# Lookahead for loading and splitting weight pieces in the item runner of a retention/conformer decoder layer

A Trainium2 kernel in Tile, reviewed for correctness before it was run.

## The reference

~~~python
import jax, jax.numpy as jnp
from jax import lax
import numpy as np
D_MODEL = 1024
BATCH = 1
SEQ = 512
DEPTH = 1
DEC_BATCH = 8
DEC_SEQ = 1
PAST_LEN = 4096
PAGE_SIZE = 128
N_RET_HEADS = 4
RET_DK = 256
RET_DV = 512
RET_QK = N_RET_HEADS * RET_DK
RET_V = N_RET_HEADS * RET_DV
CHUNK = 128
ROPE_BASE = 10000.0
CONV_CH = D_MODEL
CONV_WIDTH = 31
CONV_STATE = CONV_WIDTH - 1
D_FF = -(-(8 * D_MODEL) // (3 * 256)) * 256
EPS = 1e-6
SPLITS = [RET_QK, RET_QK, RET_V, RET_V, CONV_CH, CONV_CH, D_MODEL, D_MODEL]
D_IN = sum(SPLITS)
SPLIT_IDX = [int(v) for v in np.cumsum(SPLITS)[:-1]]
kernel_name = "retention_conformer_parallel_decoder_step"
def rms_norm(x, g):
    xf = x.astype(jnp.float32)
    out = xf * lax.rsqrt(jnp.mean(xf * xf, axis=-1, keepdims=True) + EPS)
    return (out * g.astype(jnp.float32)).astype(x.dtype)
def layer_norm(x, g, b):
    xf = x.astype(jnp.float32)
    mu = jnp.mean(xf, axis=-1, keepdims=True)
    var = jnp.mean(jnp.square(xf - mu), axis=-1, keepdims=True)
    out = (xf - mu) * lax.rsqrt(var + EPS)
    return (out * g.astype(jnp.float32) + b.astype(jnp.float32)).astype(x.dtype)
def rotary(t, pos):
    inv_freq = ROPE_BASE ** (-jnp.arange(0, RET_DK, 2, dtype=jnp.float32) / RET_DK)
    ang = pos[:, None] * inv_freq[None, :]
    cos = jnp.cos(ang)[None, :, None, :]
    sin = jnp.sin(ang)[None, :, None, :]
    t1, t2 = jnp.split(t, 2, axis=-1)
    return jnp.concatenate([t1 * cos - t2 * sin, t2 * cos + t1 * sin], axis=-1)
def retention_log_gamma():
    return jnp.log(1.0 - jnp.exp(jnp.linspace(jnp.log(1.0 / 32.0), jnp.log(1.0 / 512.0), N_RET_HEADS)))
def retention_chunk(q, k, v, s0, log_gamma):
    L = q.shape[2]
    idx = jnp.arange(L, dtype=jnp.float32)
    diff = idx[:, None] - idx[None, :]
    decay = jnp.where(diff >= 0, jnp.exp(log_gamma[:, None, None] * jnp.maximum(diff, 0.0)), 0.0)
    scores = jnp.einsum('bhid,bhjd->bhij', q, k) * decay[None]
    y = jnp.einsum('bhij,bhjv->bhiv', scores, v)
    cross_decay = jnp.exp(log_gamma[:, None] * (idx + 1.0))[None, :, :, None]
    y = y + jnp.einsum('bhid,bhdv->bhiv', q, s0) * cross_decay
    k_dec = k * jnp.exp(log_gamma[:, None] * (L - 1.0 - idx))[None, :, :, None]
    s_new = jnp.exp(log_gamma * L)[None, :, None, None] * s0 + jnp.einsum('bhjd,bhjv->bhdv', k_dec, v)
    return y, s_new
def retention_seq(q, k, v, s0, log_gamma):
    B, H, L, _ = q.shape
    if L <= CHUNK:
        return retention_chunk(q, k, v, s0, log_gamma)
    nc = L // CHUNK
    def split(t):
        return t.reshape(B, H, nc, CHUNK, t.shape[-1]).transpose(2, 0, 1, 3, 4)
    def step(s, xs):
        qc, kc, vc = xs
        y, s = retention_chunk(qc, kc, vc, s, log_gamma)
        return s, y
    s_fin, ys = lax.scan(step, s0, (split(q), split(k), split(v)))
    y = ys.transpose(1, 2, 0, 3, 4).reshape(B, H, L, ys.shape[-1])
    return y, s_fin
def mixer_sublayer(h, pos, conv_prev, ret_prev, w_in, conv_w, conv_b, conv_ln_g, conv_ln_b,
                   w_conv_out, ret_gn_g, w_ret_out, w_out):
    B, L, _ = h.shape
    z = h @ w_in
    q, k, v, g, u, a, gr, gc = jnp.split(z, SPLIT_IDX, axis=-1)
    qf = rotary(q.astype(jnp.float32).reshape(B, L, N_RET_HEADS, RET_DK), pos) * (RET_DK ** -0.5)
    kf = rotary(k.astype(jnp.float32).reshape(B, L, N_RET_HEADS, RET_DK), pos)
    vf = v.astype(jnp.float32).reshape(B, L, N_RET_HEADS, RET_DV)
    y, ret_new = retention_seq(qf.transpose(0, 2, 1, 3), kf.transpose(0, 2, 1, 3),
                               vf.transpose(0, 2, 1, 3), ret_prev.astype(jnp.float32),
                               retention_log_gamma())
    mu = jnp.mean(y, axis=-1, keepdims=True)
    var = jnp.mean(jnp.square(y - mu), axis=-1, keepdims=True)
    y = ((y - mu) * lax.rsqrt(var + EPS)).transpose(0, 2, 1, 3).reshape(B, L, RET_V)
    y = y * ret_gn_g.astype(jnp.float32)
    ret_out = (jax.nn.silu(g.astype(jnp.float32)) * y).astype(h.dtype) @ w_ret_out
    glu = u * jax.nn.sigmoid(a)
    full = jnp.concatenate([conv_prev.astype(glu.dtype), glu], axis=1)
    conv = lax.conv_general_dilated(full, conv_w[:, None, :].astype(glu.dtype), window_strides=(1,),
                                    padding='VALID', dimension_numbers=('NWC', 'WIO', 'NWC'),
                                    feature_group_count=CONV_CH) + conv_b
    conv_out = jax.nn.silu(layer_norm(conv, conv_ln_g, conv_ln_b)) @ w_conv_out
    conv_new = full[:, -CONV_STATE:, :]
    merged = jax.nn.sigmoid(gr) * ret_out + jax.nn.sigmoid(gc) * conv_out
    return merged @ w_out, conv_new, ret_new
def swiglu(h, w_gate, w_up, w_down):
    return (jax.nn.silu(h @ w_gate) * (h @ w_up)) @ w_down
def decoder_layer(x, c, pos, conv_prev, ret_prev, w_in, w_ada, b_ada, g_pre1, g_post1, g_pre2, g_post2,
                  conv_w, conv_b, conv_ln_g, conv_ln_b, w_conv_out, ret_gn_g, w_ret_out, w_out,
                  w_ffn_gate, w_ffn_up, w_ffn_down):
    mod = jax.nn.silu(c) @ w_ada + b_ada
    sh1, sc1, gt1, sh2, sc2, gt2 = [m[:, None, :] for m in jnp.split(mod, 6, axis=-1)]
    h = rms_norm(x, g_pre1) * (1.0 + sc1) + sh1
    mix, conv_new, ret_new = mixer_sublayer(h, pos, conv_prev, ret_prev, w_in, conv_w, conv_b,
                                            conv_ln_g, conv_ln_b, w_conv_out, ret_gn_g, w_ret_out, w_out)
    x = x + gt1 * rms_norm(mix, g_post1)
    h = rms_norm(x, g_pre2) * (1.0 + sc2) + sh2
    x = x + gt2 * rms_norm(swiglu(h, w_ffn_gate, w_ffn_up, w_ffn_down), g_post2)
    return x, conv_new, ret_new
def setup_inputs(seed: int = 0) -> dict:
    key = jax.random.key(seed)
    ks = jax.random.split(key, 32)
    f32 = jnp.float32
    def nrm(k, shape, scale):
        return jax.random.normal(k, shape, f32) * scale
    def gain(k, shape):
        return 1.0 + 0.01 * jax.random.normal(k, shape, f32)
    return {
        "x_prompt": nrm(ks[0], (BATCH, SEQ, D_MODEL), 1.0),
        "x_sample": nrm(ks[1], (DEC_BATCH, DEC_SEQ, D_MODEL), 1.0),
        "c_prompt": nrm(ks[2], (BATCH, D_MODEL), 1.0),
        "c_sample": nrm(ks[3], (DEC_BATCH, D_MODEL), 1.0),
        "state_ret": nrm(ks[4], (DEPTH, DEC_BATCH, N_RET_HEADS, RET_DK, RET_DV), 4.0),
        "state_conv": nrm(ks[5], (DEPTH, DEC_BATCH, CONV_STATE, CONV_CH), 0.5),
        "w_in": nrm(ks[6], (DEPTH, D_MODEL, D_IN), D_MODEL ** -0.5),
        "w_ada": nrm(ks[7], (DEPTH, D_MODEL, 6 * D_MODEL), 0.5 * D_MODEL ** -0.5),
        "b_ada": nrm(ks[8], (DEPTH, 6 * D_MODEL), 0.02),
        "g_pre1": gain(ks[9], (DEPTH, D_MODEL)),
        "g_post1": gain(ks[10], (DEPTH, D_MODEL)),
        "g_pre2": gain(ks[11], (DEPTH, D_MODEL)),
        "g_post2": gain(ks[12], (DEPTH, D_MODEL)),
        "conv_w": nrm(ks[13], (DEPTH, CONV_WIDTH, CONV_CH), CONV_WIDTH ** -0.5),
        "conv_b": nrm(ks[14], (DEPTH, CONV_CH), 0.02),
        "conv_ln_g": gain(ks[15], (DEPTH, CONV_CH)),
        "conv_ln_b": nrm(ks[16], (DEPTH, CONV_CH), 0.02),
        "w_conv_out": nrm(ks[17], (DEPTH, CONV_CH, D_MODEL), CONV_CH ** -0.5),
        "ret_gn_g": gain(ks[18], (DEPTH, RET_V)),
        "w_ret_out": nrm(ks[19], (DEPTH, RET_V, D_MODEL), RET_V ** -0.5),
        "w_out": nrm(ks[20], (DEPTH, D_MODEL, D_MODEL), D_MODEL ** -0.5),
        "w_ffn_gate": nrm(ks[21], (DEPTH, D_MODEL, D_FF), D_MODEL ** -0.5),
        "w_ffn_up": nrm(ks[22], (DEPTH, D_MODEL, D_FF), D_MODEL ** -0.5),
        "w_ffn_down": nrm(ks[23], (DEPTH, D_FF, D_MODEL), D_FF ** -0.5),
    }
def reference(x_prompt, x_sample, c_prompt, c_sample, state_ret, state_conv, w_in, w_ada, b_ada,
              g_pre1, g_post1, g_pre2, g_post2, conv_w, conv_b, conv_ln_g, conv_ln_b, w_conv_out,
              ret_gn_g, w_ret_out, w_out, w_ffn_gate, w_ffn_up, w_ffn_down):
    pos_p = jnp.arange(SEQ, dtype=jnp.float32)
    pos_s = PAST_LEN + jnp.arange(DEC_SEQ, dtype=jnp.float32)
    xp, xs = x_prompt, x_sample
    ret_p_list, ret_s_list, conv_p_list, conv_s_list = [], [], [], []
    for l in range(DEPTH):
        layer_w = (w_in[l], w_ada[l], b_ada[l], g_pre1[l], g_post1[l], g_pre2[l], g_post2[l],
                   conv_w[l], conv_b[l], conv_ln_g[l], conv_ln_b[l], w_conv_out[l], ret_gn_g[l],
                   w_ret_out[l], w_out[l], w_ffn_gate[l], w_ffn_up[l], w_ffn_down[l])
        conv0 = jnp.zeros((BATCH, CONV_STATE, CONV_CH), xp.dtype)
        ret0 = jnp.zeros((BATCH, N_RET_HEADS, RET_DK, RET_DV), jnp.float32)
        xp, conv_p, ret_p = decoder_layer(xp, c_prompt, pos_p, conv0, ret0, *layer_w)
        xs, conv_s, ret_s = decoder_layer(xs, c_sample, pos_s, state_conv[l], state_ret[l], *layer_w)
        ret_p_list.append(ret_p.astype(x_prompt.dtype))
        ret_s_list.append(ret_s.astype(state_ret.dtype))
        conv_p_list.append(conv_p.astype(x_prompt.dtype))
        conv_s_list.append(conv_s.astype(state_conv.dtype))
    ret_state_prompt = jnp.stack(ret_p_list, axis=0)
    ret_state_sample = jnp.stack(ret_s_list, axis=0)
    conv_state_prompt = jnp.stack(conv_p_list, axis=0)
    conv_state_sample = jnp.stack(conv_s_list, axis=0)
    return (xp, xs, ret_state_prompt, ret_state_sample, conv_state_prompt, conv_state_sample)
_first_inputs = setup_inputs
def setup_inputs(seed=0):
    import zlib
    import numpy as np
    out = dict(_first_inputs(seed))
    spreads = {}
    factors = {'g_pre1': 5.347,
     'g_post1': 8.0,
     'g_pre2': 8.0,
     'g_post2': 8.0,
     'conv_b': 7.214,
     'conv_ln_g': 8.0,
     'conv_ln_b': 8.0,
     'ret_gn_g': 8.0}
    for name, (base, spread) in spreads.items():
        noise = np.random.default_rng([zlib.crc32(name.encode()), seed]).standard_normal(out[name].shape)
        drawn = base * np.exp(spread * noise) if base else spread * noise
        out[name] = __import__('jax').numpy.asarray(drawn.astype(out[name].dtype))
    for name, factor in factors.items():
        out[name] = (out[name] * factor).astype(out[name].dtype)
    return out
_narrow_inputs = setup_inputs
def setup_inputs(seed=0):
    out = dict(_narrow_inputs(seed))
    wider = {'g_post1': 5.51,
     'g_pre2': 6.82,
     'g_post2': 9.68,
     'conv_ln_g': 12.0,
     'conv_ln_b': 12.0,
     'ret_gn_g': 5.76}
    for name, times in wider.items():
        mean = out[name].mean()
        out[name] = (mean + times * (out[name] - mean)).astype(out[name].dtype)
    return out
_drawn_inputs = setup_inputs
def setup_inputs(seed=0):
    import zlib
    import numpy as np
    out = dict(_drawn_inputs(seed))
    spreads = {}
    factors = {}
    for name, (base, spread) in spreads.items():
        noise = np.random.default_rng([zlib.crc32(name.encode()), seed]).standard_normal(out[name].shape)
        drawn = base * np.exp(spread * noise) if base else spread * noise
        out[name] = __import__('jax').numpy.asarray(drawn.astype(out[name].dtype))
    for name, factor in factors.items():
        out[name] = (out[name] * factor).astype(out[name].dtype)
    return out
~~~

## The kernel before

This version read memory that it had not written, or went out of bounds:

~~~text
RuntimeError: Attempt to read data for sbuf tensor T4_1008_7373 (id: 800) accessed memory that's potentially conflicting with
  - T4_987_7228 (line 72, 
~~~

Parts that the change does not touch are left out, as marked.

~~~python
from collections import deque
import numpy as np
import concourse.bass as bass
import concourse.tile as tile
from concourse import mybir
F32 = mybir.dt.float32
F32R = mybir.dt.float32r
I32 = mybir.dt.int32
AF = mybir.ActivationFunctionType
ALU = mybir.AluOpType
AX = mybir.AxisListType
PSUM = bass.MemoryType.PSUM
DRAM = bass.MemoryType.DRAM
P = 128
D = 1024
KT = 8
L = 512
NB = 8
T = L + NB
HT = T // 2
NH = 4
DK = 256
DV = 512
CW = 31
CS = CW - 1
DFF = 2816
NF = DFF // P
PAST = 4096
EPS = 1e-6
MAGIC = float(0x5F3759DF)
T4_BUFS = 44
T2_BUFS = 7
V_PRE1, V_POST1, V_PRE2, V_POST2, V_CB, V_LNG, V_LNB = (8 * i for i in range(7))
V_GN = 56
V_BADA = 72
V_CW = 120
V_GDEC = 368
V_COLS = 384
C_ONE = 128
C_SEL = 256
C_COLS = 265
def log_gamma():
    f = np.float32
    return np.log(f(1.0) - np.exp(np.linspace(np.log(f(1.0 / 32.0)), np.log(f(1.0 / 512.0)), NH, dtype=f)))
LOG_GAMMA = log_gamma()
GAMMA = [float(np.exp(np.float32(v))) for v in LOG_GAMMA]
class Item:
    def __init__(self, pe, post=None, pieces=(), cost=0.0, pre=None):
        self.pe, self.post, self.pieces, self.cost, self.pre = pe, post, list(pieces), cost, pre
class Piece:
    def __init__(self, k, src, shape, split=True):
        self.k, self.src, self.shape, self.want_split = k, src, list(shape), split
        self.raw = self.hi = self.lo = None
    def load(self):
        self.raw = self.k.t4(self.shape)
        self.k.nc.sync.dma_start(self.raw, self.src)
    def split(self):
        if self.want_split:
            self.hi, self.lo = self.k.split(self.raw, self.shape, late=self.k.late_w)
            self.raw = None
class Ctx:
    def __init__(self, tc, pools):
        self.tc, self.nc = tc, tc.nc
        self.big, self.mid, self.small, self.acc, self.ps, self.dram = pools
        self.n = 0
        self.dve_t = 0.0
        self.pe_t = 0.0
        self.hq, self.lq = deque(), deque()
        self.late, self.late_w = [], []
    def _t(self, pool, shape, dt, tag):
        self.n += 1
        return pool.tile(list(shape), dt, tag=tag, name=f"{tag}_{self.n}")
    def t4(self, shape, dt=F32):
        return self._t(self.big, shape, dt, "T4")
    def t2(self, shape, dt=F32):
        return self._t(self.mid, shape, dt, "T2")
    def sm(self, shape, tag, dt=F32):
        return self._t(self.small, shape, dt, tag)
    def pacc(self):
        return self._t(self.acc, [P, 2, 512], F32, "acc")
    def pps(self):
        return self._t(self.ps, [P, 512], F32, "ps")
    def _n(self, ap):
        n = 1
        for s in ap.shape[1:]:
            n *= s
        return n
    def dve(self, ap, rate=0.96, extra=0.0):
        self.dve_t += self._n(ap) / rate + 75 + extra
    def tt(self, out, a, b, op):
        self.dve(out)
        self.nc.vector.tensor_tensor(out=out, in0=a, in1=b, op=op)
    def add(self, out, a, b):
        self.tt(out, a, b, ALU.add)
    def sub(self, out, a, b):
        self.tt(out, a, b, ALU.subtract)
    def mul(self, out, a, b):
        self.tt(out, a, b, ALU.mult)
    def stt(self, out, a, s, b, op0, op1):
        self.dve(out, extra=40)
        self.nc.vector.scalar_tensor_tensor(out=out, in0=a, scalar=s, in1=b, op0=op0, op1=op1)
    def ts(self, out, a, s1, s2, op0, op1=None):
        self.dve(out, rate=1.92, extra=60)
        if op1 is None:
            self.nc.vector.tensor_scalar(out, a, s1, None, op0=op0)
        else:
            self.nc.vector.tensor_scalar(out, a, s1, s2, op0=op0, op1=op1)
    def act(self, out, a, func, bias=None, scale=None):
        kw = {}
        if bias is not None:
            kw["bias"] = bias
        if scale is not None:
            kw["scale"] = scale
        self.nc.scalar.activation(out, a, func, **kw)
    def copy(self, out, a):
        self.nc.scalar.copy(out, a)
    def split(self, raw, shape, tiles=None, late=None):
        if tiles is None:
            tiles = (self.t4(shape, F32R), self.t4(shape, F32R))
        hi, lo = tiles
        self.copy(hi, raw)
        if late is None:
            late = self.late
        late.append(lambda: self.sub(lo, raw, hi.bitcast(F32)))
        return hi, lo
    def settle(self, q):
        while q:
            q.pop(0)()
    def rsqrt(self, m, alloc):
        i1 = alloc(I32)
        self.ts(i1, m.bitcast(I32), 1, None, ALU.logical_shift_right)
        y = alloc(F32)
        self.ts(y.bitcast(I32), i1, -1.0, MAGIC, ALU.mult, ALU.add)
        a = alloc(F32)
        for _ in range(3):
            self.mul(a, y, y)
            self.stt(a, a, -0.5, m, ALU.mult, ALU.mult)
            self.stt(y, a, 1.5, y, ALU.add, ALU.mult)
        return y
    def rsqrt_tasks(self, q, ps_ap, n, out):
        b = {}
        def f0():
            m = self.t2([P, n])
            self.ts(m, ps_ap, 1.0 / D, EPS, ALU.mult, ALU.add)
            i1 = self.t2([P, n], I32)
            self.ts(i1, m.bitcast(I32), 1, None, ALU.logical_shift_right)
            y = self.t2([P, n])
            self.ts(y.bitcast(I32), i1, -1.0, MAGIC, ALU.mult, ALU.add)
            b["m"], b["y"], b["a"] = m, y, self.t2([P, n])
        def it(last):
            def f():
                m, y, a = b["m"], b["y"], b["a"]
                self.mul(a, y, y)
                self.stt(a, a, -0.5, m, ALU.mult, ALU.mult)
                self.stt(y, a, 1.5, y, ALU.add, ALU.mult)
                if last:
                    out["r"] = y
            return f
        self.task(q, 800, f0)
        for i in range(3):
            self.task(q, 1100, it(i == 2))
    def mm(self, out, w, x, start, stop):
        self.nc.tensor.matmul(out, lhsT=w, rhs=x, start=start, stop=stop)
    def task(self, q, cost, fn, tag=None):
        q.append((cost, fn, tag))
    def flush(self, q, tag):
        while any(t[2] == tag for t in q):
            q.popleft()[1]()
    def background(self):
        while True:
            q = self.hq if self.hq else self.lq
            if not q or self.dve_t + (0 if q is self.hq else q[0][0]) > self.pe_t:
                return
            q.popleft()[1]()
            self.settle(self.late)
    def run(self, items, dma_ahead, split_ahead):
        pieces, first = [], {}
        for i, it in enumerate(items):
            for p in it.pieces:
                if p not in first:
                    first[p] = len(pieces)
                    pieces.append(p)
        loaded = done = 0
        for it in items:
            top = max([first[p] for p in it.pieces], default=-1) + 1
            top = max(top, done - split_ahead)
            while loaded < min(len(pieces), top + split_ahead + dma_ahead):
                pieces[loaded].load()
                loaded += 1
            while done < min(len(pieces), top + split_ahead):
                pieces[done].split()
                done += 1
            if it.pre:
                it.pre()
                self.settle(self.late)
            it.pe()
            self.pe_t += it.cost
            self.background()
            if it.post:
                self.dve_t = max(self.dve_t, self.pe_t)
                it.post()
            self.dve_t = max(self.dve_t, self.pe_t - 2000.0)
            if self.late and not self.late_w and self.lq:
                self.lq.popleft()[1]()
            self.settle(self.late_w)
            self.settle(self.late)
def layer_body(tc, ins, outs):
    nc = tc.nc
    with tc.tile_pool(name="big", bufs=T4_BUFS) as big, tc.tile_pool(name="mid", bufs=T2_BUFS) as mid, \
            tc.tile_pool(name="small", bufs=1) as small, \
            tc.tile_pool(name="acc", bufs=2, space=PSUM) as acc, \
            tc.tile_pool(name="ps", bufs=4, space=PSUM) as ps, \
            tc.tile_pool(name="dram", bufs=1, space=DRAM) as dram, tc.manual_schedule():
        emit(Ctx(tc, (big, mid, small, acc, ps, dram)), ins, outs)
def halves(ap2d):
    return ap2d.rearrange("p (a b) -> p a b", a=2)
def emit(k, ins, outs):
    nc = k.nc
    mul, add, sub = k.mul, k.add, k.sub
    vec = k.sm([P, V_COLS], "vec")
    cst = k.sm([P, C_COLS], "cst")
    cT = k.sm([P, KT, 9], "cT")
    nc.scalar.dma_start(cT, ins["cT"])
    nc.gpsimd.dma_start(vec, ins["vec"])
    nc.gpsimd.dma_start(cst, ins["cst"])
    ident = cst[:, 0:P]
    ones = cst[:, C_ONE:C_ONE + P]
    sel = cst[:18, C_SEL:C_SEL + 9]
    mod = k.sm([P, 48, 9], "mod")
    X = []
    for p in range(4):
        x = k.t4([P, 2, T])
        nc.sync.dma_start(x, ins["xT"][:, 2 * p:2 * p + 2, :])
        X.append(x)
    cs32 = k.sm([P, KT, 9], "cs32")
    k.act(cs32, cT, AF.Silu)
    cs = k.sm([P, KT, 18], "cs", F32R)
    k.copy(cs[:, :, 0:9].bitcast(F32R), cs32)
    sub(cs[:, :, 9:18], cs32, cs[:, :, 0:9].bitcast(F32))
    def ada_src(blk, i):
        return ins["w_ada"][blk, i]
    def ada_finish(blk, src, ncol):
        def pe():
            t = k.pps()
            pe.t = t
            for m in range(4):
                k.mm(t[:, m * 16:m * 16 + 9], src()[:ncol, m * P:(m + 1) * P],
                     sel if ncol == 18 else ident[:9, 0:9], True, True)
        def post():
            o = blk * 4
            add(mod[:, o:o + 4, :], pe.t.rearrange("p (a b) -> p a b", b=16)[:, 0:4, 0:9],
                vec[:, V_BADA + o:V_BADA + o + 4].unsqueeze(2).to_broadcast([P, 4, 9]))
        return Item(pe, post, cost=1800)
    def ada_item(blk, native=False):
        pcs = [Piece(k, ada_src(blk, i), [P, 2, 512], split=not native) for i in range(4)]
        box = {}
        def pe():
            t = k.pps()
            box["ps"] = t
            for kt in range(KT):
                pc, s = pcs[kt // 2], kt % 2
                if native:
                    k.mm(t[:9, :], cs32[:, kt, :], pc.raw[:, s, :], kt == 0, kt == KT - 1)
                else:
                    k.mm(t[:18, :], cs[:, kt, :], pc.hi[:, s, :], kt == 0, False)
                    k.mm(t[:18, :], cs[:, kt, :], pc.lo[:, s, :], False, kt == KT - 1)
        def post():
            e = k.t2([P, 512])
            n = 9 if native else 18
            k.copy(e[:n, :], box["ps"][:n, :])
            box["e"] = e
        a = Item(pe, post, pcs, 6900 if native else 3500)
        return [a, ada_finish(blk, lambda: box["e"], 9 if native else 18)]
    def fold(t, n, out=None):
        o = out if out is not None else k.t2([P, n])
        add(o, t[:, 0, :], t[:, 1, :])
        return o
    def rms_scale(ps_ap, n):
        m = k.t2([P, n])
        k.ts(m, ps_ap, 1.0 / D, EPS, ALU.mult, ALU.add)
        return k.rsqrt(m, lambda dt: k.t2([P, n], dt))
    box = {}
    def x_stats():
        sq = []
        for p in range(4):
            s = k.t4([P, 2, T])
            k.act(s, X[p], AF.Square)
            sq.append(s)
            if p % 2:
                add(sq[p - 1], sq[p - 1], sq[p])
        add(sq[0], sq[0], sq[2])
        box["sum"] = fold(sq[0], T)
    def col_sum_pe(src, dst, scale_cost=0):
        def pe():
            t = k.pacc()
            box[dst] = t
            for a in range(2):
                k.mm(t[:, a, :HT], ones, box[src][:, a * HT:(a + 1) * HT], True, True)
        return pe
    def x_stats_post():
        t = box["xs"]
        m = k.t2([P, T])
        k.ts(halves(m), t[:, :, :HT], 1.0 / D, EPS, ALU.mult, ALU.add)
        r = k.rsqrt(m, lambda dt: k.t2([P, T], dt))
        for p in range(4):
            mul(X[p], X[p], r.unsqueeze(1).to_broadcast([P, 2, T]))
    AM = k.sm([P, KT, 9], "AM")
    def scale_of(dst, gcol, mcol):
        g = vec[:, gcol:gcol + 8].unsqueeze(2).to_broadcast([P, KT, 9])
        k.stt(dst, mod[:, mcol:mcol + 8, :], 1.0, g, ALU.add, ALU.mult)
    H = []
    def make_h():
        scale_of(AM, V_PRE1, 8)
        for p in range(4):
            for s in range(2):
                kt = 2 * p + s
                xs = X[p][:, s, L:T]
                mul(xs, xs, AM[:, kt, 1:9])
                add(xs, xs, mod[:, kt, 1:9])
                if s == 0:
                    k.act(X[p][:, s, 0:L], X[p][:, s, 0:L], AF.Identity, bias=mod[:, kt, 0:1], scale=AM[:, kt, 0:1])
                else:
                    k.ts(X[p][:, s, 0:L], X[p][:, s, 0:L], AM[:, kt, 0:1], mod[:, kt, 0:1], ALU.mult, ALU.add)
            H.append(k.split(X[p], [P, 2, T]))
        X.clear()
    def xin(S, kt, a):
        hi, lo = S[kt // 2]
        c = slice(a * HT, (a + 1) * HT)
        return hi[:, kt % 2, c], lo[:, kt % 2, c]
    def gemm_pe(wsrc, n, S, holder, sides=(0, 1)):
        def pe():
            t = k.pacc()
            holder["t"] = t
            for kt in range(n):
                wh, wl = wsrc(kt)
                for a in sides:
                    xh, xl = xin(S, kt, a)
                    k.mm(t[:, a, :HT], wh, xh, kt == 0, False)
                    k.mm(t[:, a, :HT], wh, xl, False, False)
                for a in sides:
                    xh, _ = xin(S, kt, a)
                    k.mm(t[:, a, :HT], wl, xh, False, kt == n - 1)
        return pe
    def gemm(src, S, post, n=KT, sides=(0, 1), piece=None):
        pc = piece or Piece(k, src, [P, n, P])
        holder = {}
        pe = gemm_pe(lambda kt: (pc.hi[:, kt, :], pc.lo[:, kt, :]), n, S, holder, sides)
        return Item(pe, lambda: post(holder["t"]), [pc], n * 3 * 111 * len(sides))
    def win(col):
        return ins["w_in"][col]
    def pv(t):
        return t[:, :, :HT]
    items = []
    ada = {b: ada_item(b, native=True) for b in range(4)}
    ada2 = {b: ada_item(b, native=b >= 10) for b in range(4, 12)}
    order = []
    for b in (2, 3, 0, 1):
        order.append(ada[b][0])
        if len(order) == 1:
            order.append(Item(col_sum_pe("sum", "xs"), x_stats_post, cost=870, pre=None))
    seq = [ada[2][0], Item(col_sum_pe("sum", "xs"), x_stats_post, cost=870), ada[3][0], ada[2][1], ada[0][0],
           ada[3][1], ada[1][0], ada[0][1], ada[1][1]]
    x_stats()
    items += seq
    items.append(Item(make_h, None, cost=0))
    scv = k.sm([P, KT, NB], "scv")
    glu = {}
    conv = {}
    def conv_state():
        h2 = [k.t4([P, 15, KT, NB]) for _ in range(2)]
        for i in range(2):
            nc.gpsimd.dma_start(h2[i], ins["sconv"][:, 15 * i:15 * i + 15])
        w = vec[:, V_CW:V_CW + KT * CW].rearrange("p (k t) -> p t k", t=CW)
        red = k.sm([P, KT, NB], "cred")
        def go(i):
            def f():
                mul(h2[i], h2[i], w[:, 15 * i:15 * i + 15].unsqueeze(3).to_broadcast([P, 15, KT, NB]))
            return f
        def rd(i):
            def f():
                k.dve(h2[i])
                nc.vector.tensor_reduce(out=scv if i == 0 else red, in_=h2[i].rearrange("p t k b -> p k b t"),
                                        op=ALU.add, axis=AX.X)
                if i == 1:
                    add(scv, scv, red)
                    add(scv, scv, vec[:, V_CB:V_CB + 8].unsqueeze(2).to_broadcast([P, KT, NB]))
            return f
        for i in range(2):
            k.task(k.lq, 1100, go(i))
            k.task(k.lq, 1100, rd(i))
        nc.gpsimd.dma_start(outs["conv_s"][:, 0:CS - 1], ins["sconv"][:, 1:CS])
    def conv_pair(p):
        def wcol(s, sh):
            c = V_CW + (2 * p + s) * CW + CS - sh
            return vec[:, c:c + 1]
        def first():
            conv[p] = k.t4([P, 2, T])
            c, g = conv[p], glu[p]
# ... lines 399 to 402 left out
        def tap(sh):
# ... lines 404 to 409 left out
            return f
        k.task(k.lq, 1300, first)
        for sh in range(1, CW):
            k.task(k.lq, 1300, tap(sh), tag="conv" if sh == CW - 1 else None)
# ... lines 414 to 466 left out
    def head_rows(h):
        d = hd[h]
        def pe():
            t, u = k.pps(), k.pps()
            d["rows_ps"], d["qk_ps"] = t, u
            for i, nm in enumerate(("qraw", "kraw")):
                for dt in range(2):
                    nc.tensor.transpose(t[:NB, i * DK + dt * P:i * DK + (dt + 1) * P], d[nm][:, dt, L:T], ident)
# ... lines 475 to 589 left out
    def head_scores(h):
# ... lines 591 to 596 left out
        for jt in range(4):
            i0 = min(jt * P, L - 256)
            o = jt * P - i0
            def pe(jt=jt, i0=i0):
# ... lines 601 to 787 left out
    CO = []
# ... lines 789 to 852 left out
    def with_states(seq, limit, step=1):
        out = []
        start = ns[0]
        def state_item(i):
# ... lines 857 to 864 left out
            return Item(pe)
        for n, it in enumerate(seq):
            out.append(it)
            if n % step == 0 and ns[0] < limit:
# ... lines 869 to 883 left out
    MG = []
# ... lines 885 to 908 left out
    MX = {}
    XR = []
    run2 = {}
    GT = k.sm([P, KT, 9], "GT")
# ... lines 913 to 922 left out
    def proj_post(store, key, m, sides):
        def post(t):
            if m % 2 == 0 and m // 2 not in store:
                store[m // 2] = k.t4([P, 2, T])
            dst = store[m // 2][:, m % 2, :]
            if len(sides) == 2:
                k.copy(halves(dst), pv(t))
            else:
# ... lines 931 to 1016 left out
    ACT = {}
    NLAG = 5
    def ffn(f, sides, pcs):
        def post_g(t):
            g = k.t2([P, T])
            if len(sides) == 2:
                k.act(halves(g), pv(t), AF.Silu)
            else:
                k.act(side(g, sides[0]), t[:, sides[0], :HT], AF.Silu)
            box["sg"] = g
        def post_u(t):
# ... lines 1028 to 1031 left out
            g = box["sg"]
            if len(sides) == 2:
                mul(halves(g), pv(t), halves(g))
                k.split(g, None, (hi[:, s, :], lo[:, s, :]))
# ... lines 1036 to 1051 left out
    for f in range(NLAG):
# ... lines 1053 to 1055 left out
        items += its
    items += with_states([it for f in range(NLAG, NF) for it in ffn(f, (0, 1), fpc[f])], len(us))
    Y = {}
    def down(m, sides, pcs):
        holder = {}
        post = proj_post(Y, "y", m, sides)
        res = []
        for c, pc in enumerate(pcs):
            def pe(c=c, pc=pc):
                if c == 0:
                    holder["t"] = k.pacc()
                t = holder["t"]
                for i in range(pc.shape[1]):
# ... lines 1069 to 1073 left out
                    for a in sides:
                        k.mm(t[:, a, :HT], pc.lo[:, i, :], xin(ACT, kt, a)[0], False, kt == NF - 1)
            res.append(Item(pe, (lambda: post(holder["t"])) if c == len(pcs) - 1 else None, [pc],
                            pc.shape[1] * 3 * 111 * len(sides)))
        return res
    def down_pieces(m):
        return [Piece(k, ins["w_down"][m][:, 8 * i:min(NF, 8 * i + 8), :], [P, min(8, NF - 8 * i), P])
                for i in range(3)]
    def gains2():
# ... lines 1083 to 1104 left out
    k.run(items, 2, 2)
    while k.lq:
        k.lq.popleft()[1]()
_IN_ORDER = ["xT", "cT", "vec", "cst", "w_ada", "w_in", "rope", "decay", "sconv", "sret", "w_ret_out", "w_conv_out",
             "w_out", "w_gate", "w_up", "w_down"]
_OUT_SHAPES = {
# ... lines 1111 to 1171 left out
def kernel(**inputs):
# ... lines 1173 to 1177 left out
    ins = {n: nc.dram_tensor(n, v.shape, mybir.dt.from_np(v.dtype), kind="ExternalInput").ap()
           for n, v in arrays.items()}
    outs = {n: nc.dram_tensor(n, s, F32, kind="ExternalOutput").ap() for n, s in _OUT_SHAPES.items()}
# ... lines 1181 to 1185 left out
~~~

## The change

`run` walks a list of PE work items and, ahead of each, loads the weight pieces by DMA and splits them into F32R `hi` and `lo` halves, with the `lo` subtraction deferred through `late_w` until after the item's matmuls. The new version computes `tops`, for each item the position in `pieces` just behind its last piece, and widens the split window so that the next item's pieces are always covered as well. A four-piece item thus finds all its halves finished one item earlier. Where an item still has to split its own pieces, `late_w` is settled before its matmuls are issued.

~~~diff
--- before.py
+++ after.py
@@ -180,17 +180,22 @@
                 if p not in first:
                     first[p] = len(pieces)
                     pieces.append(p)
         loaded = done = 0
-        for it in items:
-            top = max([first[p] for p in it.pieces], default=-1) + 1
-            top = max(top, done - split_ahead)
-            while loaded < min(len(pieces), top + split_ahead + dma_ahead):
+        tops = [max([first[p] for p in it.pieces], default=-1) + 1 for it in items]
+        top = 0
+        for i, it in enumerate(items):
+            top = max(top, tops[i])
+            want = max(top + split_ahead, max(tops[i:i + 2]))
+            while loaded < min(len(pieces), want + dma_ahead):
                 pieces[loaded].load()
                 loaded += 1
-            while done < min(len(pieces), top + split_ahead):
+            fresh = done < tops[i]
+            while done < min(len(pieces), want):
                 pieces[done].split()
                 done += 1
+            if fresh:
+                self.settle(self.late_w)
             if it.pre:
                 it.pre()
                 self.settle(self.late)
             it.pe()
~~~

## The check

The check is the build for the chip, then a run in the instruction-level simulator with its race detector on. The run must end, and the outputs must be finite and agree with the reference within bounds. The ways it can end:

A. it passes
B. a data race: two accesses to the same memory (SBUF, PSUM or DRAM) that nothing orders, a PSUM bank conflict among them
C. a semaphore race: a wait that different increments can meet, or an increment or clear that is not ordered with a wait and can change what the wait sees
D. deadlock or hang: instructions wait on each other for ever, whether the build finds the cycle, the simulator stops, or the run times out
E. NaN or inf turns up in an output or on the way
F. wrong values: finite, but they differ from the reference by more than the check allows
G. a read of memory that was never written or still holds another tile's data, or an access out of bounds
H. the build refuses the kernel: no space, an operand or instruction that the hardware rules do not allow, or a check of the builder such as low-precision accumulation
I. the chip stops the program with an error

## The review, before the run

**Order of `lo` writes and reads (highest risk).**
- `Piece.split` writes `hi` at once. The write of `lo` is the lambda `self.sub(lo, raw, hi.bitcast(F32))` in `late_w`.
- Before the change, item i left `done = t + 2`. A following split `ada_item` needs t..t+3, so pieces t+2 and t+3 were split in its own trip and their `lo` was written only after `it.pe()`. The matmul on `pc.lo[:, s, :]` then read a slot that still carried an older tile. This matches the reported error.
- Now `want = max(top + split_ahead, max(tops[i:i + 2]))`, so `done >= tops[i+1]` when trip i ends. `self.settle(self.late_w)` at the end of that trip writes every `lo`.
- The next trip therefore starts with its pieces complete. A piece-less item in between does no harm, since it sees the following item itself.
- The first trip has `done = 0 < tops[0] = 4`, so `fresh` is true and the queue is settled before `pe`. Its pieces are native, so the queue is empty anyway.

**Other multi-piece items.** Each `down` item has one piece. A two-piece item fits within `split_ahead = 2`. Native ada items read only `raw`, which `load` writes, and `loaded >= done` always holds.

**The `late` queue.** It is settled after `pre`, inside `background` and at the end of each trip. `make_h` splits in `pe`, and `post_u` splits in `post`. Both are settled before the next item.

**T4 slots (least trusted).** There are 44 slots, and more pieces are now live one item earlier. The worst piece counts around a split ada item, with the previous item holding one piece, are as follows.
- Old, at the ada item: 12 `hi`/`lo` for six pieces, 4 raws waiting for their subtraction, 2 raws ahead. Total 18.
- New, at the ada item: 8 + 4 `hi`/`lo`, 2 raws waiting, 2 ahead. Total 16.
- New, at the item before it: 2 + 8 `hi`/`lo`, 2 raws waiting, 2 ahead. Total 14, against about 9 before.

The peak at the ada item falls, but the item before it gains five tiles. If that item is the last reader of a large operand such as the eight tiles of `H`, the sum could pass 44, and the build would report a deadlock if a write then needs a slot that only a later instruction on the same engine frees. Two split ada items placed back to back would need 22. `ada_item` returns its finish item too, and a finish in between brings this down to 12 and then 16. The placement of `ada2` is not shown, so this stays open. The old build fitted its 18, which leaves a margin in ordinary cases.

**Start of the kernel.** The new window gives `loaded` = 8, 10, 12, 14, against the old 8, 8, 12, 12. These are single raw tiles beside `X`, the squares and the two conv-state tiles, far under 44.

**Background tasks.** Moving subtractions one item earlier shifts `dve_t` by roughly 2.3 µs, so low-priority conv tasks may move by a task or two. Conv completion rests on the later `flush` of `lns`, which is queued behind the taps. T2 pressure from `rsqrt_tasks` (`m`, `y`, `a`) moves little against 7 slots.

**SBUF space.** 44 × 4160 + 7 × 2080 = 197,600 bytes. The Trainium skill's SBUF page leaves about 208 KiB usable per partition, so about 15 KB remains for small tiles. Those visible take under 7 KB, and the change adds none.

**Races and semaphores.** Every access goes through tile objects whose dependencies are tracked. The change reorders emission and adds no untracked access. The `lo` closure keeps its own reference to `raw`, so `self.raw = None` is harmless.

**PSUM.** Accumulation flags and bank use are unchanged. In the split ada, gemm and `down` groups `kt == 0` starts the group and the last `lo` matmul stops it.

**Numerics.** The arithmetic is identical. The reciprocal square root uses a bit-trick seed and three Newton steps, which is ample. The part of the program after the old stopping point was not simulated in the previous version, so some risk remains there.

Chances: A 0.64, B 0.03, C 0.01, D 0.12, E 0.02, F 0.07, G 0.07, H 0.03, I 0.01.

Forecast: A.

## The result

The version passed the check.

## Why

**What the earlier try decides.** The version before stopped on a read of `T4_1008_7373` whose bytes were "potentially conflicting with" `T4_987_7228`. The diff touches only `run`, and the new version passes, so the fault lay in the order in which `run` emits loads, splits and matmuls.

**The `lo` halves.** `Piece.split` emits the copy into `hi` at once. It queues the write of `lo` with `late.append(lambda: self.sub(lo, raw, hi.bitcast(F32)))` on `late_w`, which the old loop emptied only after `it.pe()`.

Say the item before a split four-piece `ada_item` ended with its top at t.
- Old: that trip left `done` at t+2. The ada trip split pieces t+2 to t+5, then its matmuls read `pc.lo[:, s, :]`. For t+2 and t+3 that `lo` had no writer yet.
- New: `want = max(top + split_ahead, max(tops[i:i + 2]))` lifts `done` to t+4 one trip earlier. `self.settle(self.late_w)` at that trip's end emits the subtractions still queued, so all four are emitted before the ada trip, and the tracked dependency orders matmul after subtraction.

An item without pieces in between does no harm. Its own entry in `tops` is 0, but it sees the next item's entry.

**The `fresh` guard.** After trip i, `done` is at least `tops[i+1]`, so `fresh` can be true only on trip 0. There `want` is 6, and the first sixteen pieces are native, so `late_w` is empty. In this program the wider window does the work. By the code, the guard alone would also give a right order, with the subtractions placed directly before the matmuls that need them (not run). Dropping both brings back the old loop.

**T4 slots.** The tag has 44 slots. Around a split ada item that follows two one-piece items, the piece tiles come to 16 at the ada item (18 before). At the item in front they are:
- 10 `hi`/`lo` tiles for five pieces,
- 3 raws waiting for their subtraction,
- 2 raws loaded ahead, so 15 in all (9 before).

A much deeper look-ahead would spend these slots and could leave a load waiting for a slot that only later code frees (not run). The build went through, so the present depth fits.

**The closure's `raw`.** `self.raw = None` drops only the piece's name for the tile. The lambda still holds it, so the deferred subtraction reads the loaded data.

**PSUM and numerics.** No accumulation flag, bank or formula changed. The ada and gemm groups still begin at `kt == 0`, and the product set is the same, so the values hold once every `lo` is written.

**What stays open.** The error text is cut off before it names the reading instruction, and the placement of the `ada2` items is left out. Which ada item tripped first cannot be counted. The live total at the fullest point, and hence the spare slots, is not shown either.

## On a chip

No chip run is shown. Whether F32R `hi`/`lo` products round on silicon as in the simulator, and whether splitting one item earlier really hides the VectorE work behind the matmuls, rests on nothing shown.

## The review in hindsight

The forecast was right, and one step decided it: "The next trip therefore starts with its pieces complete." It traced `done` from t+2 to t+4, saw that the end-of-trip settle covers the next item, and closed the gap for items without pieces. It also showed that the settle under `fresh` finds an empty queue on the first trip.

One count is off. "New, at the item before it: 2 + 8 `hi`/`lo`, 2 raws waiting, 2 ahead. Total 14" starts from `done` = t+2, but behind another one-piece item `done` is only t+1. That trip splits t+1, t+2 and t+3, so three raws wait, the total is 15, and the gain over the old loop is six tiles. The figure of two is right where the item in front brings no new piece, a finish item for instance. The build fitted, so the slip did not change the outcome.

The review left the slot total open because the placement of `ada2` is left out. That was the honest limit of what could be counted.

## What to carry to other kernels

When a producer's write is deferred in a queue that is emptied after the consumer is emitted, count for the largest consumer whether the look-ahead covers all of its inputs one trip early. Here a fixed window of two pieces left two of an item's four split pieces uncovered. Check the first trip as well, where nothing has been split ahead. When the window is widened, recount the live tiles at the trip in front of the large item as well as at the item itself.
